# A change to a kernel

A Trainium2 kernel in raw Bass for eight cores. Each change is traced through the code before it is run; then its result is given, and at the end why.

## The inputs

From the reference program:

~~~python
D_MODEL = 1024
BATCH = 8
SEQ = 2048
DEPTH = 1
D_MIX = D_MODEL
N_DN_HEADS = 4
DN_HEAD_DIM = 128
D_DN = N_DN_HEADS * DN_HEAD_DIM
D_SC = D_MIX - D_DN
DN_CONV = 4
SC_CONV = 3
CHUNK = 64
D_FF = 4 * D_MODEL
EPS = 1e-6
D_IN = 4 * D_DN + 2 * N_DN_HEADS + 3 * D_SC
SPLIT_OFFSETS = (3 * D_DN, 4 * D_DN, 4 * D_DN + N_DN_HEADS, 4 * D_DN + 2 * N_DN_HEADS,
                 4 * D_DN + 2 * N_DN_HEADS + D_SC, 4 * D_DN + 2 * N_DN_HEADS + 2 * D_SC)
def setup_inputs(seed: int = 0) -> dict:
    key = jax.random.key(seed)
    ks = jax.random.split(key, 20)
    L, D = DEPTH, D_MODEL
    def nrm(k, shape, scale):
        return jax.random.normal(k, shape, jnp.float32) * scale
    def gain(k, shape):
        return 1.0 + 0.02 * jax.random.normal(k, shape, jnp.float32)
    dt = jnp.exp(jax.random.uniform(ks[9], (L, N_DN_HEADS), jnp.float32,
                                    float(np.log(1e-3)), float(np.log(1e-1))))
    return {
        "x": jax.random.normal(ks[0], (BATCH, SEQ, D), jnp.float32),
        "c": jax.random.normal(ks[1], (BATCH, D), jnp.float32),
        "w_ada": nrm(ks[2], (L, D, 6 * D), 0.5 * D ** -0.5),
        "b_ada": nrm(ks[3], (L, 6 * D), 0.01),
        "pre_mix_norm_w": gain(ks[4], (L, D)),
        "post_mix_norm_w": gain(ks[5], (L, D)),
        "w_in": nrm(ks[6], (L, D, D_IN), D ** -0.5),
        "dn_conv_w": nrm(ks[7], (L, DN_CONV, 3 * D_DN), DN_CONV ** -0.5),
        "dn_a_log": jnp.log(jax.random.uniform(ks[8], (L, N_DN_HEADS), jnp.float32, 1.0, 16.0)),
        "dn_dt_bias": dt + jnp.log(-jnp.expm1(-dt)),
        "dn_norm_w": gain(ks[10], (L, DN_HEAD_DIM)),
        "sc_conv_w": nrm(ks[11], (L, SC_CONV, D_SC), SC_CONV ** -0.5),
        "w_out": nrm(ks[12], (L, D_MIX, D), D_MIX ** -0.5),
        "pre_ffn_norm_w": gain(ks[13], (L, D)),
        "post_ffn_norm_w": gain(ks[14], (L, D)),
        "w_ff1": nrm(ks[15], (L, D, D_FF), D ** -0.5),
        "w_ff2": nrm(ks[16], (L, D_FF, D), D_FF ** -0.5),
    }
~~~

## The kernel

This version passes the check below. Parts that the changes do not touch are left out, as marked.

~~~python
import contextlib
import numpy as np
import ml_dtypes
import concourse.bass as bass
import concourse.mybir as mybir
from concourse.bass_utils import run_bass_kernel_spmd
F32 = mybir.dt.float32
BF16 = mybir.dt.bfloat16
ALU = mybir.AluOpType
AF = mybir.ActivationFunctionType
NCORES = 8
SEQ = 2048
D = 1024
DIN = 3592
NH = 4
DH = 128
DFF = 4096
EPS = 1e-6
NT = SEQ // 128
GT = 4
NGR = NT // GT
GTOK = GT * 128
NEG = -1e9
WIN_C0 = [0, 512, 1024, 1536, 2056, 2568, 3080]
WIN_Q, WIN_Z, WIN_B, WIN_C, WIN_H = 0, 3, 4, 5, 6
GATE_C0 = 2048
TB = 2
NG = NT // TB
NHS = 8
NBLK = NG * 4
NPRE = 4
NACC = 3
DN_STEPS = 25
GATE_STEP = 23
NSET = 3
NPD = 4
START = 0.6
CHAIN = 0.75
def v4(ap):
    return ap.rearrange("p (h n) -> p h n", h=4)
def bc_inner(col4):
    return col4.unsqueeze(2).to_broadcast([128, 4, 128])
def bc_mid(m):
    return m.unsqueeze(1).to_broadcast([128, 4, 128])
class Ticks:
    def __init__(self):
        self.parts = [{}, {}, {}]
        self.now = 0
        self.small = set()
    def room(self, lag):
        while any(self.now + lag + d in self.small for d in (-1, 0, 1)):
            lag += 1
        self.small.add(self.now + lag)
        return lag
    def put(self, part, lag, step):
        self.parts[part].setdefault(self.now + lag, []).append(step)
    def listed(self):
        end = max(max(p) for p in self.parts if p) + 1
        return [s for n in range(end) for p in self.parts for s in p.get(n, [])]
def spread(items, a, b):
    return [(a + (b - a) * (i + 0.5) / len(items), it) for i, it in enumerate(items)]
PE_MARKS = ["gr", "tr", "mk", "kk", "qk", "x0"]
# ... lines 63 to 65 left out
ACT_MARKS = ["egr", "DT", "X0"]
# ... lines 67 to 69 left out
DVE_MARKS = ["kdec", "vtok", "BT", "att", "W0", "Y1", "qke"] + ["Y%d" % _k for _k in range(2, 7)] + ["r", "S", "ov", "on", "onz"]
POOL_MARKS = ["grep", "dg", "pw"]
PE_AT = {m: i + 1 for i, m in enumerate(PE_MARKS)}
ACT_AT = {m: i + 1 for i, m in enumerate(ACT_MARKS)}
DVE_AT = {m: i + 1 for i, m in enumerate(DVE_MARKS)}
POOL_AT = {m: i + 1 for i, m in enumerate(POOL_MARKS)}
PD_FILLS = ["gr", "kk", "qk", "x0"]
# ... lines 77 to 79 left out
PD_FREED = {"gr": ("act", "DT"), "kk": ("dve", "BT"), "qk": ("dve", "att"), "x0": ("act", "X0"),
# ... lines 81 to 83 left out
PD_STEP = {"gr": (1, 3), "kk": (4, 4), "qk": (5, 5), "x0": (6, 6), "s1": (19, 19), "pr": (20, 20), "o": (21, 23), "s3": (21, 21)}
# ... lines 85 to 87 left out
    def __init__(self):
        self.empty = [(b, None) for b in range(NPD)]
        self.held = {}
        self.use = {}
    def step(self, t, k):
        fills = [m for m in PD_FILLS if PD_STEP[m][0] == k]
        if len(fills) > len(self.empty):
            return False
        for m in fills:
            b, was = self.empty.pop(0)
            self.use[(t, m)] = (b, was)
            self.held[(t, m)] = b
        for m in PD_FILLS:
            if PD_STEP[m][1] == k:
                self.empty.append((self.held.pop((t, m)), (t, m)))
        return True
def order_a():
# ... lines 105 to 141 left out
    def ln_group(g, at, gap):
        for p in range(2):
            t0 = g * GT + 2 * p
            base = at + p * 4 * gap
            for a in range(2):
                for k in range(3):
                    tk.put(1, base + a * gap + k, ("ln", t0 + a, 0, k))
            tk.put(1, base + 2 * gap + 2, ("ht", t0 // 2, 0, 0))
            tk.put(0, base + 2 * gap + 3, ("ht", t0 // 2, 0, 1))
# ... lines 151 to 170 left out
    for r in range(NGR + 1):
# ... lines 172 to 190 left out
        while units or cur or ada or side or (more and tk.now - t0 < n_tick) or (not more and (ready or min(done) < DN_STEPS)):
            n = tk.now - t0
            if cur:
                half(*cur, 1)
                cur = None
            else:
                due = [x for x in ready if x[0] <= tk.now and r > 1 and conv_at.get((x[1][1] // GT * 4 + 3, 2), tk.now) < tk.now]
# ... lines 198 to 233 left out
OA, PD_USE = order_a()
OB = order_b()
RING = {}
# ... lines 237 to 239 left out
RING_USER = {n: key for key, n in RING.items()}
RING_DONE = {}
# ... lines 242 to 245 left out
PRE_USE = {}
# ... lines 247 to 249 left out
PRE_USER = {n: key for key, n in PRE_USE.items()}
ACC_USE = {}
# ... lines 252 to 254 left out
ACC_USER = {n: key for key, n in ACC_USE.items()}
T0_USE = [(_s[0], _s[1]) for _s in OA if (_s[0] == "ht" and _s[3] == 0) or (_s[0] == "dn" and _s[3] == 24) or (_s[0] == "lnb" and _s[3] == 7 and _s[1] % 2 == 0)]
T1_USE = [(_s[0], _s[1]) for _s in OA if (_s[0] == "ht" and _s[3] == 0) or (_s[0] == "dn" and _s[3] == 2) or (_s[0] == "lnb" and _s[3] == 7 and _s[1] % 2 == 0)]
SM_AT = {}
# ... lines 259 to 261 left out
FF_AT = [("q", 12 * NGR - 1, 0, 2), ("dn", NT - 5, 0, 22), [s for s in OA if s[0] == "sc" and s[2:] == (2, 2)][-1]]
FF_AT.append(max(FF_AT[1], FF_AT[2], key=OA.index))
def build_program():
    nc = bass.Bass("TRN2", target_bir_lowering=False)
    def din(name, shape, dt=F32):
        return nc.dram_tensor(name, list(shape), dt, kind="ExternalInput").ap()
# ... lines 268 to 288 left out
    out_d = nc.dram_tensor("out", [SEQ, D], F32, kind="ExternalOutput").ap()
    st = contextlib.ExitStack()
    with st:
        TOTAL = 212736
        arena_t = st.enter_context(nc.sbuf_tensor("arena", [128, TOTAL // 2], BF16))
        class Arena:
            def __init__(self, base, size):
                self.base, self.size, self.cur = base, size, 0
            def alloc(self, nbytes, dt=BF16):
                nbytes = (nbytes + 15) // 16 * 16
                assert self.cur + nbytes <= self.size, (self.cur, nbytes, self.size)
                off = self.base + self.cur
                self.cur += nbytes
                ap = arena_t[:, off // 2:(off + nbytes) // 2]
                return ap.bitcast(F32) if dt == F32 else ap
        P_SZ, R1_SZ, R3_SZ, A_SZ = 16 * 1024, 64 * 1024, 34 * 1024, 64 * 1024
        BS_SZ = TOTAL - (P_SZ + R1_SZ + R3_SZ + A_SZ)
        R1_BASE, R3_BASE, A_BASE, BS_BASE = P_SZ, P_SZ + R1_SZ, P_SZ + R1_SZ + R3_SZ, P_SZ + R1_SZ + R3_SZ + A_SZ
        AP_ = Arena(0, P_SZ)
        R1 = arena_t[:, R1_BASE // 2:R3_BASE // 2]
        R3 = arena_t[:, R3_BASE // 2:A_BASE // 2]
        RA = arena_t[:, A_BASE // 2:BS_BASE // 2]
        WIN_BYTES = 8 * DIN * 2
        A1t = Arena(R1_BASE + WIN_BYTES, R1_SZ - WIN_BYTES)
        AA = Arena(A_BASE, A_SZ)
# ... lines 314 to 316 left out
        pbanks = [st.enter_context(nc.psum_tensor("pb%d" % i, [128, 512], F32)) for i in range(6)]
        pbanks = [t[:, :] for t in pbanks]
        ptbs = [st.enter_context(nc.psum_tensor("ptb%d" % i, [128, 1024], BF16)) for i in range(2)]
        ptbs = [t[:, :] for t in ptbs]
        PD = pbanks[2:6]
# ... lines 322 to 338 left out
        nwc = smallc[:, 60:61]
        cwt = AP_.alloc(12 * 4 * 4, F32).rearrange("p (c j) -> p c j", c=12)
        scwt = AP_.alloc(4 * 3 * 4, F32).rearrange("p (c j) -> p c j", c=4)
        modc = AP_.alloc(4 * 8 * 4, F32).rearrange("p (v k) -> p v k", v=4)
# ... lines 343 to 354 left out
        yT = o17[:, :, 0:SEQ]
        qkvT = [AA.alloc(12 * GTOK * 2).rearrange("p (c n) -> p c n", c=12)]
        hT3 = AA.alloc(8 * GTOK * 2).rearrange("p (k n) -> p k n", k=8)
        hTs = [ocatT[:, :, (g + 1) * GTOK:(g + 2) * GTOK] for g in range(NGR - 1)] + [hT3]
        wst2 = [hT3, wout_r[:, 4096:8192].rearrange("p (k n) -> p k n", k=8)]
        xin2 = wout_r[:, 2048:4096].bitcast(F32)
        PREB = (GTOK + 3) * 4
        PRE = [AA.alloc(PREB, F32) for _ in range(2)]
        ACC = [AA.alloc(GTOK * 4, F32) for _ in range(2)]
        late_r = AA.alloc(12 * GTOK * 2)
        qkvT.append(late_r.rearrange("p (c n) -> p c n", c=12))
        Sst = AA.alloc(2048, F32)
        XN = [ABt.alloc(2048) for _ in range(2)]
        xin = ABt.alloc(4096, F32)
        PRE.append(ABt.alloc(PREB, F32))
        PRE.append(A1t.alloc(PREB, F32))
        ACC.append(A1t.alloc(GTOK * 4, F32))
        SQ_r = A1t.alloc(2 * GTOK * 2)
        SQ = SQ_r.rearrange("p (c n) -> p c n", c=2)
        gx, ax, ss = A1t.alloc(128, F32), A1t.alloc(128, F32), A1t.alloc(128, F32)
        Lk, GG = A1t.alloc(64, F32), A1t.alloc(128, F32)
        class Group:
            def __init__(self):
                self.gl, self.vks = ABs.alloc(128, F32), ABs.alloc(128, F32)
                self.bd, self.egl, self.qeps = ABs.alloc(64, F32), ABs.alloc(64, F32), ABs.alloc(64, F32)
        GRP = [Group(), Group()]
        halo = ABs.alloc(12 * 3 * 4, F32).rearrange("p (c j) -> p c j", c=12)
        halo2 = ABs.alloc(4 * 2 * 4, F32).rearrange("p (c j) -> p c j", c=4)
        SCOL = [ABs.alloc(16, F32) for _ in range(4)]
        class Set:
            def __init__(self):
                self.grep = AA.alloc(2048, F32)
                gb = self.grep.bitcast(BF16)
                self.X = gb[:, 0:512]
                self.Y = self.vn = gb[:, 512:1024]
                self.egr = self.r = AA.alloc(1024)
                self.DT = self.W = AA.alloc(1024)
                self.BT = self.on = AA.alloc(1024)
                self.att = AA.alloc(1024)
                self.kdec = AA.alloc(1024)
                self.oc = ABs.alloc(48, F32)
        set_base = A_BASE + AA.cur
        DNS = [Set() for _ in range(NSET)]
        XE = [late_r[:, i * 2048:(i + 1) * 2048].bitcast(F32) for i in range(3)]
        XE += [Arena(set_base + i * 4096, 4096).alloc(4096, F32) for i in range(5)]
        assert set_base + 5 * 4096 <= A_BASE + AA.cur
        def x_of(t):
            return XE[t] if t < 8 else xin2 if t in (9, 11) else xin
# ... lines 403 to 405 left out
        XB = [None, None, AB2.alloc(4096, F32), AB2.alloc(4096, F32)]
        hidT = [AB2.alloc(NHS * TB * 128 * 2).rearrange("p (k n) -> p k n", k=NHS) for _ in range(2)]
        XB[0], XB[1] = AB2.alloc(4096, F32), AB2.alloc(4096, F32)
        RT = [AB2.alloc(2048, F32) for _ in range(2)]
        BCL = [ABs.alloc(16, F32) for _ in range(2)]
        BCE = [ABs.alloc(16, F32) for _ in range(2)]
        XN2 = [SQ_r, ACC[2].bitcast(BF16), early.bitcast(BF16)]
        ETM = [crep_r.bitcast(F32), masks_r.bitcast(F32)]
        def xn2_of(t):
            return XN2[min(t, 2)]
        def sem(name):
            return st.enter_context(nc.semaphore(name))
        const_in = [sem("const_in%d" % i) for i in range(12)]
        ones_set = sem("ones_set")
        cact_act = sem("cact_act")
        cact_dve = sem("cact_dve")
        coef_pool = sem("coef_pool")
        wst_in = [sem("wst_in%d" % i) for i in range(4)]
        wst2_in = [sem("wst2_in%d" % i) for i in range(2)]
        bst_in = [sem("bst_in%d" % i) for i in range(2)]
        ada_dve = sem("ada_dve")
        win_in = [sem("win_in%d" % i) for i in range(7)]
        gate_in = sem("gate_in")
        wout_in = [sem("wout_in%d" % i) for i in range(2)]
        wout_rdy = sem("wout_rdy")
        ring_pe = sem("ring_pe")
        sm_act = sem("sm_act")
        xe_in = [sem("xe_in%d" % i) for i in range(4)]
        xin_in = [sem("xin_in%d" % i) for i in range(2)]
        ln_act = sem("ln_act")
        ln_pool = sem("ln_pool")
        ht_pe = sem("ht_pe")
        hT_act = sem("hT_act")
        hT_dve = sem("hT_dve")
        halo_set = sem("halo_set")
        pre_head = sem("pre_head")
        pre_act = sem("pre_act")
        tap_act = sem("tap_act")
        conv0, conv1, conv2 = sem("conv0"), sem("conv1"), sem("conv2")
        halo_saved = sem("halo_saved")
        tanh_act = sem("tanh_act")
        qk_dve = sem("qk_dve")
        sq_dve = sem("sq_dve")
        zt_act = sem("zt_act")
        zg_dve = sem("zg_dve")
        sc_act = sem("sc_act")
        pre2_head = sem("pre2_head")
        sc_ch = sem("sc_ch")
        halo2_saved = sem("halo2_saved")
        sc_tap = sem("sc_tap")
        sc_conv0, sc_conv1 = sem("sc_conv0"), sem("sc_conv1")
        sc_dve = sem("sc_dve")
        gb_pool = sem("gb_pool")
        gb_act = sem("gb_act")
        yo_act = sem("yo_act")
        yo_dve = sem("yo_dve")
        s_set = sem("s_set")
        d_pe = [sem("d_pe%d" % i) for i in range(NSET)]
        d_act = [sem("d_act%d" % i) for i in range(NSET)]
        d_dve = [sem("d_dve%d" % i) for i in range(NSET)]
        d_pool = [sem("d_pool%d" % i) for i in range(NSET)]
        ff1_in = [sem("ff1_in%d" % i) for i in range(8)]
        ff2_in = [sem("ff2_in%d" % i) for i in range(8)]
        xb_in = [sem("xb_in%d" % i) for i in range(4)]
        lb_act, lb_dve, lb_pe, lb_pool = sem("lb_act"), sem("lb_dve"), sem("lb_pe"), sem("lb_pool")
# ... lines 471 to 478 left out
        ADA_POS = {0: 1, 1: 0, 3: 3, 4: 2}
        ADA_INC = {0: 1, 1: 2, 2: 2, 3: 1, 4: 2, 5: 2}
        ada_after = np.cumsum([ADA_INC[j // 2] for j in range(12)]).tolist()
        BST_USE = {j: i for i, j in enumerate([4, 5, 10, 11])}
        GBP, GBA = 11, 6
        def ring_done(kind, idx, part):
            return RING_DONE[(kind, idx, part)]
        def ring_bank(kind, idx, part):
            return pbanks[RING[(kind, idx, part)] % 2]
        def pre_of(kind, idx):
            return PRE[PRE_USE[(kind, idx)] % NPRE]
        def acc_of(kind, idx):
            return ACC[ACC_USE[(kind, idx)] % NACC]
        def mark(sems, table, size, t, m):
            return sems[t % NSET], t // NSET * size + table[m]
        def pe_mark(t, m):
            return mark(d_pe, PE_AT, len(PE_MARKS), t, m)
        def act_mark(t, m):
            return mark(d_act, ACT_AT, len(ACT_MARKS), t, m)
        def dve_mark(t, m):
            return mark(d_dve, DVE_AT, len(DVE_MARKS), t, m)
        def pool_mark(t, m):
            return mark(d_pool, POOL_AT, len(POOL_MARKS), t, m)
        def set_bank(t, m):
            return PD[PD_USE[(t, m)][0]]
        def x_landed(eng, t):
            if t < 8:
                eng.wait_ge(xe_in[t // 2], 32)
            elif t in (9, 11):
                eng.wait_ge(xin_in[1], 16 * (t // 2 - 3))
            else:
                eng.wait_ge(xin_in[0], 16 * (t // 2 - 3 if t < 12 else t - 9))
        def heads():
            return [slice(h * 128, (h + 1) * 128) for h in range(NH)]
        def pre_free(eng, kind, idx):
            n = PRE_USE[(kind, idx)]
            if n < NPRE:
                return
            was, j = PRE_USER[n - NPRE]
            if was == "q":
                eng.wait_ge(qk_dve, j + 1)
                eng.wait_ge(halo_saved, j + 1)
            elif was == "z":
                eng.wait_ge(zg_dve, j + 1)
            else:
                eng.wait_ge(sc_conv1, j + 1)
                eng.wait_ge(halo2_saved, j + 1)
        def acc_free(eng, kind, idx):
            n = ACC_USE[(kind, idx)]
            if n < NACC:
                return
            was, j = ACC_USER[n - NACC]
            if was == "q":
                eng.wait_ge(qk_dve, j + 1)
            else:
                eng.wait_ge(sc_dve, j + 1)
        def old_group(eng, g, m):
            if g >= 2:
                for t in range(4 * (g - 2) + 1, 4 * (g - 2) + 4):
                    eng.wait_ge(*dve_mark(t, m))
        def pe_program(pe):
            def fill(kind, idx, part):
                n = RING[(kind, idx, part)]
                if n - 2 < 4:
                    pe.wait_ge(ada_dve, ada_after[n - 2])
                    return pbanks[n % 2]
                was, j, at = RING_USER[n - 2]
                if was == "q":
                    pe.wait_ge(tap_act, j + 1)
                elif was == "z":
                    pe.wait_ge(zg_dve, j + 1)
                elif was == "sc":
                    pe.wait_ge((sc_act, sc_ch, sc_dve)[at], j + 1)
                elif was == "op":
                    pe.wait_ge(yo_dve, 2 * j + at + 1)
                elif was == "ada":
                    pe.wait_ge(ada_dve, ada_after[j])
                else:
                    pe.wait_ge(sm_act, SM_AT[(was, j)])
                return pbanks[n % 2]
            def ada(j, ps):
                stg = wst[j] if j < 4 else wst2[j % 2]
                if j < 4:
                    pe.wait_ge(wst_in[j], 16)
                else:
                    pe.wait_ge(wst2_in[j % 2], 16 * (j // 2 - 1))
                if j // 2 in (2, 5):
                    for kc in range(8):
                        i = pe.matmul(ps, lhsT=crep[:, kc, :], rhs=stg[:, kc, :], start=(kc == 0), stop=(kc == 7))
                else:
                    for fb in range(4):
                        for kc in range(8):
                            i = pe.matmul(ps[:, fb:fb + 1], lhsT=stg[:, kc, fb * 128:(fb + 1) * 128], rhs=cactb[:, kc:kc + 1],
                                          start=(kc == 0), stop=(kc == 7))
                i.then_inc(ring_pe, 1)
            def t_free(uses, n, act_side):
                if n == 0:
                    return
                was, j = uses[n - 1]
                if was == "ht":
                    pe.wait_ge(hT_act if act_side else hT_dve, 4 * (j + 1))
                elif was == "dn":
                    pe.wait_ge(*(act_mark(j, "oc") if act_side else dve_mark(j, "vtok")))
                else:
                    pe.wait_ge(h2_act if act_side else h2_dve, 4)
            def lnb(t):
                pe.wait_ge(lb_act, 2 * t + 2)
                if t >= 2:
                    pe.wait_ge(h2_act, 4 * (t // 2))
                    pe.wait_ge(h2_dve, 4 * (t // 2))
                elif t == 0:
                    t_free(T0_USE, T0_USE.index(("lnb", 0)), True)
                    t_free(T1_USE, T1_USE.index(("lnb", 0)), False)
                for kc in range(8):
                    at = (kc % 4) * 256 + t % 2 * 128
                    i = pe.transpose(ptbs[kc // 4][:, at:at + 128], xn2_of(t)[:, kc * 128:(kc + 1) * 128], ident)
                i.then_inc(lb_pe, 1)
            pe.wait_ge(cact_dve, 13)
            for j in range(4):
                if j >= 2:
                    pe.wait_ge(ada_dve, ada_after[j - 2])
                ada(j, pbanks[j % 2])
            for kind, idx, part, step in OA:
# ... lines 602 to 669 left out
                elif kind == "dn":
# ... lines 671 to 674 left out
                    def bank(m):
                        was = PD_USE[(t, m)][1]
                        if was is not None:
                            eng, at = PD_FREED[was[1]]
                            pe.wait_ge(*(act_mark if eng == "act" else dve_mark)(was[0], at))
                        return set_bank(t, m)
# ... lines 681 to 813 left out
        def act_program(act):
            act.wait_ge(const_in[5], 16)
            act.activation(out=negA, in_=alog, func=AF.Exp).then_inc(cact_act, 1)
            act.wait_ge(const_in[6], 16)
            act.activation(out=cact, in_=ccol, func=AF.Exp, scale=-1.0).then_inc(cact_act, 1)
            def lnb(t, k):
                xb, xn2 = XB[t % 4], xn2_of(t)
                bc = BCL[t % 2]
                if k == 4:
                    act.wait_ge(lb_dve, 5 * t + 5)
                    act.activation(out=xn2, in_=xb, func=AF.Square, accum_out=bc[:, 2:3]).then_inc(lb_act, 1)
                elif k == 6:
                    act.wait_ge(lb_pool, 4 * t + 4)
                    act.activation(out=xn2, in_=xb, func=AF.Identity, scale=bc[:, 3:4]).then_inc(lb_act, 1)
            def h2(g):
                act.wait_ge(lb_pe, TB * (g + 1))
                for kc in range(4):
                    act.activation(out=yT[:, kc, g * 256:(g + 1) * 256], in_=ptbs[0][:, kc * 256:(kc + 1) * 256], func=AF.Identity,
                                   bias=modc[:, 3, kc:kc + 1], scale=modc[:, 2, kc:kc + 1]).then_inc(h2_act, 1)
            for kind, idx, part, step in OA:
                if kind == "ln":
                    sc, xn = SCOL[idx % 4], XN[idx % 2]
                    if step == 0:
                        x_landed(act, idx)
                        if idx >= 2:
                            act.wait_ge(ht_pe, idx // 2)
                        act.activation(out=xn, in_=x_of(idx), func=AF.Square, accum_out=sc[:, 0:1]).then_inc(ln_act, 1)
                    elif step == 2:
                        act.wait_ge(ln_pool, 2 * idx + 2)
                        act.activation(out=xn, in_=x_of(idx), func=AF.Identity, scale=sc[:, 1:2]).then_inc(ln_act, 1)
                elif kind == "ht" and step == 1:
                    g = idx // 2
                    act.wait_ge(ht_pe, idx + 1)
                    if idx == 0:
                        act.wait_ge(ada_dve, ada_after[3])
                    if idx == 6:
                        act.wait_ge(ada_dve, ada_after[11])
                    for kc in range(4):
                        act.activation(out=hTs[g][:, kc, idx % 2 * 256:(idx % 2 + 1) * 256], in_=ptbs[0][:, kc * 256:(kc + 1) * 256], func=AF.Identity,
                                       bias=modc[:, 1, kc:kc + 1], scale=modc[:, 0, kc:kc + 1]).then_inc(hT_act, 1)
                elif kind == "gates":
                    act.wait_ge(ring_pe, ring_done(kind, idx, part))
                    if idx >= 1:
                        act.wait_ge(gb_pool, GBP * (idx - 1) + 9)
                    act.copy(out=gx, in_=ring_bank(kind, idx, part)[:, 0:32]).then_inc(sm_act, 1)
                elif kind == "q":
                    c = idx % 12
                    ps, pre, acc = ring_bank("q", idx, 0), pre_of("q", idx), acc_of("q", idx)
                    if step == 2:
                        act.wait_ge(ring_pe, ring_done(kind, idx, 0))
                        pre_free(act, "q", idx)
                        act.copy(out=pre[:, 3:3 + GTOK], in_=ps).then_inc(pre_act, 1)
                        acc_free(act, "q", idx)
                        if idx == 0:
                            act.wait_ge(cact_dve, 14)
                        act.activation(out=acc, in_=ps, func=AF.Identity, scale=cwt[:, c, 3:4]).then_inc(tap_act, 1)
                    elif step == 6:
                        act.wait_ge(conv2, idx + 1)
                        act.activation(out=pre[:, 0:GTOK], in_=acc, func=AF.Tanh).then_inc(tanh_act, 1)
                elif kind == "ssq" and step == 1:
                    b = idx % 4
                    act.wait_ge(ring_pe, ring_done(kind, idx, part))
                    if idx >= 4:
                        act.wait_ge(gb_pool, GBP * (idx // 4 - 1) + 9)
                    act.copy(out=ss[:, b * 8:b * 8 + 8], in_=ring_bank(kind, idx, part)[:, 0:8]).then_inc(sm_act, 1)
                elif kind == "gb":
                    G = GRP[idx % 2]
                    if step == 1:
                        act.wait_ge(gb_pool, GBP * idx + 5)
                        act.activation(out=ax, in_=ax, func=AF.Exp, scale=-1.0).then_inc(gb_act, 1)
                        act.wait_ge(gb_act, GBA * idx + 1)
                        act.activation(out=ax, in_=ax, func=AF.Ln, bias=1.0).then_inc(gb_act, 1)
                        act.wait_ge(sm_act, SM_AT[("ssq", 4 * idx + 3)])
                        act.activation(out=Lk.rearrange("p (t h) -> p t h", t=4), in_=ss[:, 16:32].rearrange("p (h t) -> p t h", t=4), func=AF.Ln, bias=EPS).then_inc(gb_act, 1)
                        act.wait_ge(gb_act, GBA * idx + 3)
                        old_group(act, idx, "ov")
                        act.activation(out=G.vks.rearrange("p (t c) -> p t c", t=4)[:, :, 4:8], in_=Lk.rearrange("p (t h) -> p t h", t=4), func=AF.Exp, scale=0.5).then_inc(gb_act, 1)
                    elif step == 3:
                        act.wait_ge(ring_pe, ring_done(kind, idx, part))
                        act.copy(out=GG, in_=ring_bank(kind, idx, part)[:, 0:32]).then_inc(sm_act, 1)
                    elif step == 5:
                        act.wait_ge(gb_pool, GBP * idx + GBP)
                        act.activation(out=G.vks.rearrange("p (t c) -> p t c", t=4)[:, :, 0:4], in_=Lk.rearrange("p (t h) -> p t h", t=4), func=AF.Exp).then_inc(gb_act, 1)
                        act.activation(out=G.egl, in_=GG[:, 16:32], func=AF.Exp).then_inc(gb_act, 1)
                elif kind == "z" and step == 2:
                    act.wait_ge(ring_pe, ring_done(kind, idx, part))
                    pre_free(act, "z", idx)
                    act.activation(out=pre_of("z", idx)[:, 0:GTOK], in_=ring_bank("z", idx, 0), func=AF.Tanh, scale=0.5).then_inc(zt_act, 1)
                elif kind == "sc":
                    pre = pre_of("sc", idx)
                    if part == 0 and step == 2:
                        act.wait_ge(ring_pe, ring_done(kind, idx, part))
                        pre_free(act, "sc", idx)
                        act.copy(out=pre[:, 3:3 + GTOK], in_=ring_bank("sc", idx, 0)).then_inc(sc_act, 1)
                    elif part == 1 and step == 3:
                        act.wait_ge(sc_ch, idx + 1)
                        acc_free(act, "sc", idx)
                        if idx == 0:
                            act.wait_ge(const_in[8], 16)
                        act.activation(out=acc_of("sc", idx), in_=pre[:, 3:3 + GTOK], func=AF.Identity, scale=scwt[:, idx % 4, 2:3]).then_inc(sc_tap, 1)
                elif kind == "op" and step == 2:
                    act.wait_ge(ring_pe, ring_done(kind, idx, part))
                    u = 2 * idx + part
                    if u > 0:
                        act.wait_ge(yo_act, u)
                    act.activation(out=junk0, in_=ring_bank("op", idx, part), func=AF.Square, accum_out=ysq[:, u:u + 1]).then_inc(yo_act, 1)
                elif kind == "lnb":
                    lnb(idx, step)
                elif kind == "h2":
                    h2(idx)
                elif kind == "dn":
                    t, g = idx, idx // GT
                    B, G, inc = DNS[t % NSET], GRP[g % 2], d_act[t % NSET]
                    if step == 1:
                        act.wait_ge(*pe_mark(t, "gr"))
                        act.activation(out=B.egr, in_=set_bank(t, "gr"), func=AF.Exp).then_inc(inc, 1)
                    elif step == 3:
                        act.wait_ge(*pe_mark(t, "mk"))
                        act.wait_ge(gb_pool, GBP * g + 10)
                        for h, hs in enumerate(heads()):
                            c = t % GT * 4 + h
                            i = act.activation(out=B.DT[:, hs], in_=set_bank(t, "gr")[:, hs], func=AF.Exp, bias=G.bd[:, c:c + 1])
                        i.then_inc(inc, 1)
                    elif step == 6:
# ... lines 938 to 949 left out
                    elif step == 21:
                        act.wait_ge(*pe_mark(t, "o"))
                        for h, hs in enumerate(heads()):
                            i = act.activation(out=B.on[:, hs], in_=set_bank(t, "o")[:, hs], func=AF.Square, accum_out=B.oc[:, h:h + 1])
                        i.then_inc(inc, 1)
                        act.wait_ge(*dve_mark(t, "S"))
# ... lines 956 to 959 left out
            for kind, i0, i1, i2 in OB:
# ... lines 961 to 964 left out
                elif kind == "ff1":
                    n = i0 * 4 + i1
                    act.wait_ge(f1_pe, n + 1)
                    if n >= 2:
                        act.wait_ge(sqr_dve, n - 1)
                    act.activation(out=RT[n % 2], in_=pbanks[n % 2], func=AF.Relu).then_inc(relu_act, 1)
                elif kind == "epi":
                    g, a = i0, i1
                    t = g * TB + a
                    if i2 == 0:
# ... lines 975 to 977 left out
                        for nh in range(2):
                            act.activation(out=yT[:, 4 * nh:4 * nh + 4, t * 128:(t + 1) * 128], in_=v4(pbanks[2 + 2 * a + nh]), func=AF.Square,
                                           accum_out=BCE[t % 2][:, nh:nh + 1]).then_inc(ep_act, 1)
        def dve_program(dve):
            dve.memset(onesb, 1.0).then_inc(ones_set, 1)
            dve.memset(onesf, 1.0).then_inc(ones_set, 1)
            dve.wait_ge(cact_act, 1)
            dve.tensor_scalar(out=negA, in0=negA, scalar1=-1.0, scalar2=None, op0=ALU.mult).then_inc(cact_dve, 1)
            dve.wait_ge(cact_act, 2)
            dve.tensor_scalar(out=cact, in0=cact, scalar1=1.0, scalar2=None, op0=ALU.add).then_inc(cact_dve, 1)
            dve.wait_ge(cact_dve, 2)
            dve.reciprocal(out=cact, in_=cact).then_inc(cact_dve, 1)
            dve.wait_ge(cact_dve, 3)
            dve.tensor_tensor(out=cact, in0=ccol, in1=cact, op=ALU.mult).then_inc(cact_dve, 1)
            dve.wait_ge(cact_dve, 4)
            dve.tensor_copy(out=cactb, in_=cact).then_inc(cact_dve, 1)
            dve.wait_ge(ones_set, 2)
            for kc in range(8):
                dve.tensor_scalar(out=crep[:, kc, :], in0=onesb, scalar1=cact[:, kc:kc + 1], scalar2=None, op0=ALU.mult).then_inc(cact_dve, 1)
            dve.wait_ge(const_in[7], 16)
            dve.tensor_scalar(out=cwt, in0=cwt, scalar1=0.5, scalar2=None, op0=ALU.mult).then_inc(cact_dve, 1)
            def ada(j, ps):
                vec, half = j // 2, j % 2
                had = ada_after[j] - ADA_INC[vec]
                dve.wait_ge(ring_pe, j + 1 if j < 4 else ring_done("ada", j, 0))
                if vec in (2, 5):
# ... lines 1004 to 1006 left out
                    dve.wait_ge(bst_in[1], 16 * (u + 1))
                    dve.tensor_tensor(out=Gs, in0=ps, in1=Gs, op=ALU.add).then_inc(ada_dve, 1)
                    dve.wait_ge(ada_dve, had + 1)
                    dve.tensor_tensor(out=Gs, in0=Gs, in1=bst, op=ALU.mult).then_inc(ada_dve, 1)
                else:
# ... lines 1012 to 1015 left out
                    dst = modc[:, ci, half * 4:(half + 1) * 4]
                    dve.tensor_tensor(out=dst, in0=ps[:, 0:4], in1=badac[:, vec, half * 4:(half + 1) * 4], op=ALU.add).then_inc(ada_dve, 1)
                    if vec in (1, 4):
                        wn = wnc[:, 0 if vec == 1 else 1, half * 4:(half + 1) * 4]
                        dve.wait_ge(ada_dve, had + 1)
                        dve.scalar_tensor_tensor(out=dst, in0=dst, scalar=1.0, in1=wn, op0=ALU.add, op1=ALU.mult).then_inc(ada_dve, 1)
            def lnb(t, k):
                bc, xb = BCL[t % 2], XB[t % 4]
                tmp = xn2_of(t).bitcast(F32)
                if k == 0:
                    dve.wait_ge(yo_act, 2 * t + 2)
                    if t >= 2:
                        dve.wait_ge(lb_act, 2 * (t - 1))
                    dve.tensor_tensor(out=bc[:, 0:1], in0=ysq[:, 2 * t:2 * t + 1], in1=ysq[:, 2 * t + 1:2 * t + 2], op=ALU.add).then_inc(lb_dve, 1)
                elif k in (2, 3):
                    nh = k - 2
# ... lines 1032 to 1043 left out
                    dve.wait_ge(lb_dve, 5 * t + 2 * nh + 2)
                    dve.tensor_tensor(out=xb[:, hs], in0=xb[:, hs], in1=tmp, op=ALU.add).then_inc(lb_dve, 1)
            def h2(g):
                dve.wait_ge(lb_pe, TB * (g + 1))
                for kc in range(4, 8):
                    dve.tensor_scalar(out=yT[:, kc, g * 256:(g + 1) * 256], in0=ptbs[1][:, (kc - 4) * 256:(kc - 3) * 256],
                                      scalar1=modc[:, 2, kc:kc + 1], scalar2=modc[:, 3, kc:kc + 1], op0=ALU.mult, op1=ALU.add).then_inc(h2_dve, 1)
            for j in range(4):
                ada(j, pbanks[j % 2])
            for kind, idx, part, step in OA:
                if kind == "ht" and step == 1:
                    g = idx // 2
                    dve.wait_ge(ht_pe, idx + 1)
                    if idx == 0:
                        dve.wait_ge(ada_dve, ada_after[3])
                    if idx == 6:
                        dve.wait_ge(ada_dve, ada_after[11])
                    for kc in range(4, 8):
                        dve.tensor_scalar(out=hTs[g][:, kc, idx % 2 * 256:(idx % 2 + 1) * 256], in0=ptbs[1][:, (kc - 4) * 256:(kc - 3) * 256],
                                          scalar1=modc[:, 0, kc:kc + 1], scalar2=modc[:, 1, kc:kc + 1], op0=ALU.mult, op1=ALU.add).then_inc(hT_dve, 1)
                elif kind == "q":
                    g, c = idx // 12, idx % 12
                    if step < 3:
                        continue
                    pre, acc = pre_of("q", idx), acc_of("q", idx)
                    if 3 <= step < 6:
                        j = step - 3
                        if j == 0:
                            dve.wait_ge(tap_act, idx + 1)
                            dve.wait_ge(pre_act, idx + 1)
                            dve.wait_ge(pre_head, idx + 1)
                        else:
                            dve.wait_ge((conv0, conv1)[j - 1], idx + 1)
                        dve.scalar_tensor_tensor(out=acc, in0=pre[:, j:j + GTOK], scalar=cwt[:, c, j:j + 1], in1=acc, op0=ALU.mult, op1=ALU.add).then_inc((conv0, conv1, conv2)[j], 1)
                    elif step == 7:
                        dve.wait_ge(tanh_act, idx + 1)
                        if c == 0 and g >= 2:
                            for t in range(4 * (g - 2), 4 * (g - 2) + 4):
                                dve.wait_ge(*pe_mark(t, "s3"))
                                dve.wait_ge(*dve_mark(t, "r"))
                        dve.scalar_tensor_tensor(out=qkvT[g % 2][:, c, :], in0=pre[:, 0:GTOK], scalar=1.0, in1=acc, op0=ALU.add, op1=ALU.mult).then_inc(qk_dve, 1)
                elif kind == "ssq" and step == 0:
                    g, b = idx // 4, idx % 4
                    dve.wait_ge(qk_dve, g * 12 + 2 * b + 2)
                    if idx >= 1:
                        dve.wait_ge(ring_pe, ring_done("ssq", idx - 1, 0))
                    qq = qkvT[g % 2][:, 2 * b:2 * b + 2, :]
                    dve.tensor_tensor(out=SQ, in0=qq, in1=qq, op=ALU.mult).then_inc(sq_dve, 1)
                elif kind == "z" and step == 3:
                    dve.wait_ge(zt_act, idx + 1)
                    dve.scalar_tensor_tensor(out=ocatT[:, 0:4, idx * 128:(idx + 1) * 128], in0=v4(pre_of("z", idx)[:, 0:GTOK]), scalar=1.0, in1=v4(ring_bank("z", idx, 0)),
                                             op0=ALU.add, op1=ALU.mult).then_inc(zg_dve, 1)
                elif kind == "sc" and step >= 2:
                    c, g = idx % 4, idx // 4
                    if part == 1:
                        pre = pre_of("sc", idx)
                        if step == 2:
                            dve.wait_ge(ring_pe, ring_done(kind, idx, part))
                            dve.wait_ge(sc_act, idx + 1)
                            dve.tensor_tensor(out=pre[:, 3:3 + GTOK], in0=ring_bank("sc", idx, 1), in1=pre[:, 3:3 + GTOK], op=ALU.mult).then_inc(sc_ch, 1)
                        elif step in (4, 5):
                            j = step - 4
                            acc = acc_of("sc", idx)
                            if j == 0:
                                dve.wait_ge(sc_tap, idx + 1)
                                dve.wait_ge(pre2_head, idx + 1)
                            else:
                                dve.wait_ge(sc_conv0, idx + 1)
                            dve.scalar_tensor_tensor(out=acc, in0=pre[:, 1 + j:1 + j + GTOK], scalar=scwt[:, c, j:j + 1], in1=acc, op0=ALU.mult, op1=ALU.add).then_inc((sc_conv0, sc_conv1)[j], 1)
                    elif part == 2:
                        dve.wait_ge(ring_pe, ring_done(kind, idx, part))
                        dve.wait_ge(sc_conv1, idx + 1)
                        dve.tensor_tensor(out=ocatT[:, 4 + c, g * GTOK:(g + 1) * GTOK], in0=ring_bank("sc", idx, 2), in1=acc_of("sc", idx), op=ALU.mult).then_inc(sc_dve, 1)
                elif kind == "op":
                    if step == 0 and idx == 0 and part == 0:
# ... lines 1119 to 1132 left out
                elif kind == "dn":
# ... lines 1134 to 1169 left out
                    elif step == 21:
# ... lines 1171 to 1176 left out
                        for h, hs in enumerate(heads()):
                            c = t % GT * 4 + h
                            i = dve.scalar_tensor_tensor(out=Sst[:, hs], in0=Sst[:, hs], scalar=G.egl[:, c:c + 1], in1=set_bank(t, "s3")[:, hs], op0=ALU.mult, op1=ALU.add)
                        i.then_inc(inc, 1)
                    elif step == 22:
                        dve.wait_ge(*act_mark(t, "sq"))
                        dve.wait_ge(gb_pool, GBP * (g + 1))
                        dve.scalar_tensor_tensor(out=B.oc[:, 4:8], in0=B.oc[:, 0:4], scalar=1.0 / DH, in1=G.qeps[:, t % GT * 4:t % GT * 4 + 4], op0=ALU.mult, op1=ALU.add).then_inc(inc, 1)
                    elif step == 23:
                        dve.wait_ge(*pool_mark(t, "pw"))
# ... lines 1187 to 1190 left out
            for kind, i0, i1, i2 in OB:
# ... lines 1192 to 1203 left out
                elif kind == "epi":
# ... lines 1205 to 1207 left out
                    if i2 == 1:
                        dve.wait_ge(ep_act, 2 * t + 2)
                        dve.tensor_tensor(out=bc[:, 2:3], in0=bc[:, 0:1], in1=bc[:, 1:2], op=ALU.add).then_inc(ep_dve, 1)
                    elif i2 == 3:
                        dve.wait_ge(ep_pool, 2 * t + 2)
                        for nh in range(2):
                            dve.scalar_tensor_tensor(out=ETM[nh], in0=pbanks[2 + 2 * a + nh], scalar=bc[:, 3:4], in1=Gf[:, nh * 512:(nh + 1) * 512], op0=ALU.mult, op1=ALU.mult).then_inc(ep_dve, 1)
                    elif i2 == 4:
                        for nh in range(2):
                            hs = slice(nh * 512, (nh + 1) * 512)
                            dve.wait_ge(ep_dve, 5 * t + 2 + nh)
                            dve.tensor_tensor(out=xb[:, hs], in0=xb[:, hs], in1=ETM[nh], op=ALU.add).then_inc(ep_dve, 1)
        def pool_program(pool):
            for j in range(4):
# ... lines 1222 to 1237 left out
            pool.tensor_copy(out=bias8[:, 0:4], in_=dtb).then_inc(coef_pool, 1)
            pool.wait_ge(cact_dve, 1)
            pool.tensor_copy(out=coef8[:, 0:4], in_=negA).then_inc(coef_pool, 1)
            pool.wait_ge(coef_pool, 7)
            pool.wait_ge(halo_set, 2)
            def root(out, in_, scale, shift, done, before):
                pool.tensor_scalar(out=out, in0=in_, scalar1=scale, scalar2=shift, op0=ALU.mult, op1=ALU.add).then_inc(done, 1)
                pool.wait_ge(done, before + 1)
                pool.tensor_tensor(out=out, in0=out, in1=nhalf[:, 0:1], op=ALU.pow).then_inc(done, 1)
            def lnb(t, k):
                bc = BCL[t % 2]
                if k == 1:
                    pool.wait_ge(lb_dve, 5 * t + 1)
                    root(bc[:, 1:2], bc[:, 0:1], 1.0 / D, EPS, lb_pool, 4 * t)
                elif k == 5:
                    pool.wait_ge(lb_act, 2 * t + 1)
                    root(bc[:, 3:4], bc[:, 2:3], 1.0 / D, EPS, lb_pool, 4 * t + 2)
            def load_ff1(i):
                pool.dma_start(out=ff1_s[i], in_=wff1_d[:, :, i * 512:(i + 1) * 512]).then_inc(ff1_in[i], 16)
            def load_ff2(i):
                pool.dma_start(out=ff2_s[:, i * 4:(i + 1) * 4, :], in_=wff2_d[:, i * 4:(i + 1) * 4, :]).then_inc(ff2_in[i], 16)
            for kind, idx, part, step in OA:
                if kind == "ln" and step == 1:
                    sc = SCOL[idx % 4]
                    pool.wait_ge(ln_act, 2 * idx + 1)
                    root(sc[:, 1:2], sc[:, 0:1], 1.0 / D, EPS, ln_pool, 2 * idx)
                elif kind == "q" and step == 2:
                    c = idx % 12
                    pre = pre_of("q", idx)
                    pre_free(pool, "q", idx)
                    if idx >= 12:
                        pool.wait_ge(halo_saved, idx - 11)
                    pool.tensor_copy(out=pre[:, 0:3], in_=halo[:, c, :]).then_inc(pre_head, 1)
                    pool.wait_ge(pre_act, idx + 1)
                    pool.wait_ge(pre_head, idx + 1)
                    pool.tensor_copy(out=halo[:, c, :], in_=pre[:, GTOK:GTOK + 3]).then_inc(halo_saved, 1)
                elif kind == "sc" and part == 0 and step == 2:
                    c = idx % 4
                    pre_free(pool, "sc", idx)
                    if idx >= 4:
                        pool.wait_ge(halo2_saved, idx - 3)
                    pool.tensor_copy(out=pre_of("sc", idx)[:, 1:3], in_=halo2[:, c, :]).then_inc(pre2_head, 1)
                elif kind == "sc" and part == 1 and step == 3:
                    pool.wait_ge(sc_ch, idx + 1)
                    pool.wait_ge(pre2_head, idx + 1)
                    pool.tensor_copy(out=halo2[:, idx % 4, :], in_=pre_of("sc", idx)[:, GTOK + 1:GTOK + 3]).then_inc(halo2_saved, 1)
                elif kind == "gb":
                    G = GRP[idx % 2]
                    g0 = GBP * idx
                    u8, s8 = gx.rearrange("p (t c) -> p t c", t=4), G.gl.rearrange("p (t c) -> p t c", t=4)
                    th = [128, 4, 8]
                    if step == 0:
                        pool.wait_ge(sm_act, SM_AT[("gates", idx)])
                        if idx >= 1:
                            pool.wait_ge(gb_act, GBA * (idx - 1) + 6)
                        pool.tensor_tensor(out=u8, in0=u8, in1=sgn8.unsqueeze(1).to_broadcast(th), op=ALU.mult).then_inc(gb_pool, 1)
                        pool.wait_ge(gb_pool, g0 + 1)
                        pool.tensor_tensor(out=u8, in0=u8, in1=bias8.unsqueeze(1).to_broadcast(th), op=ALU.add).then_inc(gb_pool, 1)
                        pool.wait_ge(gb_pool, g0 + 2)
                        pool.tensor_scalar(out=ax, in0=gx, scalar1=-1.0, scalar2=0.0, op0=ALU.mult, op1=ALU.max).then_inc(gb_pool, 1)
                        pool.wait_ge(gb_pool, g0 + 3)
                        pool.tensor_scalar(out=gx, in0=gx, scalar1=0.0, scalar2=None, op0=ALU.max).then_inc(gb_pool, 1)
                        pool.wait_ge(gb_pool, g0 + 4)
                        pool.tensor_tensor(out=ax, in0=ax, in1=gx, op=ALU.add).then_inc(gb_pool, 1)
                    elif step == 2:
                        old_group(pool, idx, "ov")
                        pool.wait_ge(gb_act, GBA * idx + 2)
                        pool.wait_ge(gb_pool, g0 + 5)
                        pool.tensor_tensor(out=G.gl, in0=gx, in1=ax, op=ALU.add).then_inc(gb_pool, 1)
                        pool.wait_ge(gb_pool, g0 + 6)
                        pool.tensor_tensor(out=s8, in0=s8, in1=coef8.unsqueeze(1).to_broadcast(th), op=ALU.mult).then_inc(gb_pool, 1)
                        pool.wait_ge(sm_act, SM_AT[("ssq", 4 * idx + 3)])
                        pool.tensor_scalar(out=G.qeps.rearrange("p (t h) -> p t h", t=4), in0=ss[:, 0:16].rearrange("p (h t) -> p t h", t=4),
                                           scalar1=EPS * DH, scalar2=EPS * EPS * DH, op0=ALU.mult, op1=ALU.add).then_inc(gb_pool, 1)
                        pool.wait_ge(gb_act, GBA * idx + 4)
                        pool.wait_ge(gb_pool, g0 + 7)
                        pool.tensor_tensor(out=G.bd.rearrange("p (t h) -> p t h", t=4), in0=s8[:, :, 4:8], in1=Lk.rearrange("p (t h) -> p t h", t=4), op=ALU.subtract).then_inc(gb_pool, 1)
                    elif step == 4:
# ... lines 1316 to 1318 left out
                        pool.wait_ge(gb_pool, g0 + 10)
                        pool.tensor_tensor(out=Lk, in0=G.bd, in1=GG[:, 16:32], op=ALU.add).then_inc(gb_pool, 1)
                elif kind == "ada":
                    if idx < 10:
# ... lines 1323 to 1381 left out
        def sp_program(sp):
            loads = [(ident, identb_d), (tri, tri_d), (masks, masks_d), (nwc, nw_d), (dtb, dtb_d.partition_broadcast(128)),
                     (alog, alog_d.partition_broadcast(128)), (ccol, ccol_d), (cwt, cw_d), (scwt, scw_d), (badac, badac_d), (wnc[:, 0, :], wprec_d), (wnc[:, 1, :], wpreffnc_d)]
            def load_x(t, signal):
                sp.dma_start(out=x_of(t), in_=x_d[t * 128:(t + 1) * 128, :]).then_inc(signal, 16)
# ... lines 1387 to 1398 left out
            def load_b(j):
                vec, half = j // 2, j % 2
                cols = slice(half * 512, (half + 1) * 512)
                sp.dma_start(out=(Gm if vec == 2 else Gf)[:, cols], in_=bada_d[j * 512:(j + 1) * 512].partition_broadcast(128)).then_inc(bst_in[0], 16)
                sp.dma_start(out=bst, in_=(wpost_d if vec == 2 else wpostffn_d)[cols].partition_broadcast(128)).then_inc(bst_in[1], 16)
# ... lines 1404 to 1434 left out
def _consts():
    i = np.arange(128)
    ident = np.eye(128, dtype=np.float32).astype(ml_dtypes.bfloat16)
    tri = (i[:, None] <= i[None, :]).astype(np.float32)
    m = np.zeros((128, 8, 128), np.float32)
    for k in range(7):
        s = 1 << k
        same = (i[:, None] // (2 * s)) == (i[None, :] // (2 * s))
        low = same & ((i[:, None] % (2 * s)) >= s) & ((i[None, :] % (2 * s)) < s)
        lv = -(low | (i[:, None] == i[None, :])).astype(np.float32)
        m[:, k, :] = lv.T if k == 0 else lv
    m[:, 7, :] = np.where(i[None, :] >= i[:, None], 0.0, NEG)
    return dict(ident_bf=ident, tri=tri, masks=m.astype(ml_dtypes.bfloat16))
def make_in_maps(x, c, w_ada, b_ada, pre_mix_norm_w, post_mix_norm_w, w_in, dn_conv_w, dn_a_log, dn_dt_bias,
# ... lines 1449 to 1471 left out
def kernel(**inputs):
    nc = build_program()
    in_maps = make_in_maps(**inputs)
    res = run_bass_kernel_spmd(nc, in_maps, core_ids=list(range(NCORES)))
    return np.stack([np.asarray(r["out"], dtype=np.float32) for r in res.results], axis=0)
~~~

## The check

Each version is built for the chip and then run in the instruction-level simulator with its race detector on. The run must end, and the outputs must be finite and agree with the reference within bounds. A version can fail by a data race, a semaphore race, a deadlock, NaN or inf, wrong values, a read of memory that it has not written, or a refusal by the build. The simulator fills memory that was never written with NaN and refuses most reads of bytes that still belong to an earlier tile. The race detector takes semaphore waits and drains, with what follows from them, as order. Queue order serves between TensorE's matmuls and transposes, except in the row-tile case below; on another engine it does not order a compute instruction's write after an earlier compute instruction's read, whatever the distance. It also counts as data races, when nothing orders them, two engines on one PSUM bank and 32-partition quadrant, reads included; two matmuls from different row tiles of one tiling mode into one bank and quadrant; and two Pool instructions in which different Q7 cores both read or both write the same 16 partitions, the cores being counted from each operand's start partition. A wait on an engine's compute instruction covers its earlier compute instructions. Most reads of SBUF or PSUM bytes last written under another tensor's name are refused, padding included.

## Change 1, to the kernel above

~~~diff
--- before.py
+++ after.py
@@ -1069,11 +1069,11 @@
                     if 3 <= step < 6:
                         j = step - 3
                         if j == 0:
-                            dve.wait_ge(tap_act, idx + 1)
+                            continue
+                        if j == 1:
                             dve.wait_ge(pre_act, idx + 1)
                             dve.wait_ge(pre_head, idx + 1)
-                        else:
-                            dve.wait_ge((conv0, conv1)[j - 1], idx + 1)
+                        dve.wait_ge((conv0, conv1)[j - 1], idx + 1)
                         dve.scalar_tensor_tensor(out=acc, in0=pre[:, j:j + GTOK], scalar=cwt[:, c, j:j + 1], in1=acc, op0=ALU.mult, op1=ALU.add).then_inc((conv0, conv1, conv2)[j], 1)
                     elif step == 7:
                         dve.wait_ge(tanh_act, idx + 1)
@@ -1271,6 +1271,15 @@
                     pool.wait_ge(pre_act, idx + 1)
                     pool.wait_ge(pre_head, idx + 1)
                     pool.tensor_copy(out=halo[:, c, :], in_=pre[:, GTOK:GTOK + 3]).then_inc(halo_saved, 1)
+                elif kind == "q" and step == 3:
+                    c = idx % 12
+                    pre, acc = pre_of("q", idx), acc_of("q", idx)
+                    pool.wait_ge(tap_act, idx + 1)
+                    pool.wait_ge(pre_act, idx + 1)
+                    pool.wait_ge(pre_head, idx + 1)
+                    if idx == 0:
+                        pool.wait_ge(cact_dve, 14)
+                    pool.scalar_tensor_tensor(out=acc, in0=pre[:, 0:GTOK], scalar=cwt[:, c, 0:1], in1=acc, op0=ALU.mult, op1=ALU.add).then_inc(conv0, 1)
                 elif kind == "sc" and part == 0 and step == 2:
                     c = idx % 4
                     pre_free(pool, "sc", idx)
~~~

### Trace

1. Hunks.
- Hunk 1, DVE, `kind == "q"`, steps 3 to 5. Step 3 (j = 0) becomes `continue`. Step 4 (j = 1) gains the `pre_act` and `pre_head` waits. The `conv0`/`conv1` wait is now taken for j = 1 and 2. The DVE wait on `tap_act` goes. Buffers are `pre`, `acc` and `cwt`.
- Hunk 2, Pool. A new branch for `kind == "q" and step == 3` waits on `tap_act`, `pre_act`, `pre_head` and, once, `cact_dve` 14. It issues one `scalar_tensor_tensor` over `acc`, `pre[:, 0:GTOK]` and `cwt[:, c, 0:1]`, and increments `conv0`.

2. Is every tap still done once? DVE formerly did j = 0, 1, 2 with `pre[:, j:j + GTOK]` and `cwt[:, c, j:j + 1]`. Pool now does j = 0 with `pre[:, 0:GTOK]` and `cwt[:, c, 0:1]`, using the same operators and the same `acc`. ACT still writes tap 3 through `scale=cwt[:, c, 3:4]`. The sum order stays 3, 0, 1, 2, all F32. For idx 0 c is 0; for idx 25 c is 1; for idx 47 c is 11. Both engines derive c from `idx % 12`, so the values are unchanged.

3. Does a step 3 item exist in `OA`, and does Pool reach it? The generator `half` is partly left out, but the old DVE branch did its j = 0 only on a step 3 item, and `conv0` was awaited for every idx, so the items exist. In the Pool chain the new `elif` follows `kind == "q" and step == 2` and precedes the `sc` branches. The printed branches ahead of it test `ln` step 1 and `q` step 2, and neither takes a step 3 item. Closed by the chain's own conditions.

4. Counting `conv0`. Before, DVE gave one increment per idx; now Pool gives one per idx and the DVE tuple `(conv0, conv1, conv2)[j]` never reaches index 0.
- idx 0: Pool makes it 1, DVE step 4 waits for 1.
- idx 25: 26 against `idx + 1` = 26.
- idx 47: 48 against 48.
There is a single incrementing engine. Could the increment of idx + 1 meet the wait of idx early? That would need Pool's later instruction to finish before its earlier one. The Trainium skill's PSUM page gives GpSimd's queue as strict FIFO, and every core takes its share of instruction N before N+1. A later increment therefore cannot stand in for the earlier one.

5. RAW on `acc`. ACT writes `acc` and increments `tap_act`. Pool runs `pool.wait_ge(tap_act, idx + 1)` before its read and write. DVE step 4 waits on `conv0`, so ACT's write is ordered before DVE through Pool. Step 5 waits on `conv1`. The chain ACT, Pool, DVE, DVE has a semaphore at each link.

6. RAW on `pre`. `pre[:, 3:3 + GTOK]` comes from ACT (`pre_act`) and `pre[:, 0:3]` from Pool (`pre_head`). Is Pool's read of its own head copy safe? The Trainium skill's GPSIMD page warns that consecutive Pool instructions are no barrier between the cores. Here `pool.wait_ge(pre_head, idx + 1)` stands before the new read, so that does not arise. DVE repeats both waits at step 4.

7. RAW on `cwt`. DVE halves `cwt` in place and brings `cact_dve` to 14: 5 increments through `cactb`, 8 for `crep`, 1 for `cwt`. The SP load is ordered before that by `const_in[7]`. Pool waits for 14 at idx 0 and, as its waits block its queue, later trips stay behind it. The DVE reads at step 4 follow `conv0`, which follows that wait. No unhalved weight can be read.

8. Reuse of `pre`. Pool now reads `pre[:, 0:GTOK]`; who overwrites it?
- ACT's `Tanh` into `pre[:, 0:GTOK]` waits on `conv2`; conv2 follows conv1, which follows conv0.
- The next user of the slot goes through `pre_free`, which for a `q` owner waits `qk_dve, j + 1`. `qk_dve` follows `tanh_act`, hence also conv0.
Pool's own later head copy passes the same `pre_free`, so its write after the earlier Pool read rests on a semaphore. Ordered.

9. Reuse of `acc`. The slot comes back after NACC = 3 uses. ACT's next write takes `acc_free`: `qk_dve` for a `q` owner, later than conv0. If the earlier owner was `sc`, ACT waited on `sc_dve`, and Pool follows ACT by `tap_act`. `ACC[2]` is also `XN2[1]`, written in `lnb`; DVE has passed `conv0` for every slot owner whose `qk_dve` it issued, and ACT's `lnb` writes follow `lb_dve`. For `ff1` data that may land on this region the waits are left out, but any wait covering the final `qk_dve` read also covers the Pool read.

10. What did the removed `tap_act` wait on DVE protect besides `acc`? It told DVE that ACT had read the ring bank. PE still waits on `tap_act` itself in `fill`, so the bank's reuse is guarded there. DVE gets the same knowledge one step later through `conv0`; its printed ring-bank accesses wait on `ring_pe`, whose fill took that `tap_act` wait. No PSUM operand is added to Pool.

11. Can Pool now stall in a cycle? At step 2 of the same idx Pool already waits `pre_act, idx + 1`, so ACT's prefix up to its copy was already required. The new demand is `acc_free` and the scaled write. For idx 4 with `acc` last held by q 1, ACT needs `qk_dve` 2, a DVE step 7. In the old code DVE step 3 waited on this same `tap_act`, so that step 7 had to precede step 3 of idx 4 on DVE, and in `OA`. The printed cross-engine waits point to the same item or to earlier ones in the same list, the new edges go from step 2 to 3 and from 3 to 4, so they run forward. The lines of `order_a` and some `dn` branches are left out; the printed lines give no cycle.

12. Pool core partitions. `acc`, `pre` and `cwt` all span 128 partitions from 0. Core k touches 16k to 16k + 15 for every operand, and the Pool copies beside it (`halo`, head) do likewise. No two different cores meet in one 16-partition block.

13. Is the operand form legal on Pool? All operands are F32 in SBUF, with a [128, 1] F32 pointer scalar and in-place output over the same pattern. GpSimd is barred from PSUM, which is not used here. Yet the other printed Pool arithmetic is `tensor_scalar` with immediates, `tensor_tensor` and `tensor_copy`; no printed Pool line uses `scalar_tensor_tensor` or a pointer scalar. The Trainium skill does not say whether the Pool engine takes this instruction. The question stays open, and it is the one route to a refusal by the build.

14. Weighing. Values, counts, reuse and wait direction hold on the printed lines. The riskiest new access is Pool's read-modify-write of `acc`, closed by `pool.wait_ge(tap_act, idx + 1)` before it and `dve.wait_ge((conv0, conv1)[j - 1], idx + 1)` after it. The remaining doubt is a build refusal of this instruction on Pool, which would come before any run. With no printed line against it, the forecast is a pass with considerable reserve.

Verdict before the run: it passes the check (chance of passing: 59 in 100).

### Result

The version was refused by the build.

~~~text
ValueError: I-13192: Engine Pool is invalid for TensorScalarPtr instruction. Must be DVE. A scalar_tensor_tensor runs only on the Vector engine (DVE), and the compiler refuses the program. Use nc.vector.scalar_tensor_tensor
  line 1482, in kernel: nc = build_program()
  line 1441, in build_program: block.gpsimd(pool_program)
  line 1282, in pool_program: pool.scalar_tensor_tensor(out=acc, in0=pre[:, 0:GTOK], scalar=cwt[:, c, 0:1], in1=acc, op0=ALU.mult, op1=ALU.add).then_inc(conv0, 1)
~~~

## Trying a fix

Step 13 of the trace left this open: it named the Pool `scalar_tensor_tensor` with its `[128, 1]` pointer scalar as the one route to a refusal, and I-13192 refuses Pool for that TensorScalarPtr, at line 1282. The repair tried here uses Pool forms already printed, `tensor_tensor` with a broadcast, and needs a place for the product.

~~~diff
--- before.py
+++ after.py
@@ -443,4 +443,5 @@
         tap_act = sem("tap_act")
         conv0, conv1, conv2 = sem("conv0"), sem("conv1"), sem("conv2")
+        tap_pool = sem("tap_pool")
         halo_saved = sem("halo_saved")
         tanh_act = sem("tanh_act")
@@ -1067,13 +1068,13 @@
                         continue
                     pre, acc = pre_of("q", idx), acc_of("q", idx)
-                    if 3 <= step < 6:
-                        j = step - 3
-                        if j == 0:
-                            continue
+                    if 3 <= step < 5:
+                        j = step - 2
                         if j == 1:
+                            dve.wait_ge(tap_act, idx + 1)
                             dve.wait_ge(pre_act, idx + 1)
                             dve.wait_ge(pre_head, idx + 1)
-                        dve.wait_ge((conv0, conv1)[j - 1], idx + 1)
-                        dve.scalar_tensor_tensor(out=acc, in0=pre[:, j:j + GTOK], scalar=cwt[:, c, j:j + 1], in1=acc, op0=ALU.mult, op1=ALU.add).then_inc((conv0, conv1, conv2)[j], 1)
+                        else:
+                            dve.wait_ge(conv0, idx + 1)
+                        dve.scalar_tensor_tensor(out=acc, in0=pre[:, j:j + GTOK], scalar=cwt[:, c, j:j + 1], in1=acc, op0=ALU.mult, op1=ALU.add).then_inc((conv0, conv1)[j - 1], 1)
                     elif step == 7:
                         dve.wait_ge(tanh_act, idx + 1)
@@ -1272,5 +1273,5 @@
                     pool.wait_ge(pre_head, idx + 1)
                     pool.tensor_copy(out=halo[:, c, :], in_=pre[:, GTOK:GTOK + 3]).then_inc(halo_saved, 1)
-                elif kind == "q" and step == 3:
+                elif kind == "q" and step == 5:
                     c = idx % 12
                     pre, acc = pre_of("q", idx), acc_of("q", idx)
@@ -1280,5 +1281,8 @@
                     if idx == 0:
                         pool.wait_ge(cact_dve, 14)
-                    pool.scalar_tensor_tensor(out=acc, in0=pre[:, 0:GTOK], scalar=cwt[:, c, 0:1], in1=acc, op0=ALU.mult, op1=ALU.add).then_inc(conv0, 1)
+                    pool.wait_ge(conv1, idx + 1)
+                    pool.tensor_tensor(out=pre[:, 0:GTOK], in0=pre[:, 0:GTOK], in1=cwt[:, c, 0:1].to_broadcast([128, GTOK]), op=ALU.mult).then_inc(tap_pool, 1)
+                    pool.wait_ge(tap_pool, idx + 1)
+                    pool.tensor_tensor(out=acc, in0=acc, in1=pre[:, 0:GTOK], op=ALU.add).then_inc(conv2, 1)
                 elif kind == "sc" and part == 0 and step == 2:
                     c = idx % 4
~~~

Pool keeps tap 0 as two `tensor_tensor` instructions. It runs last, after `conv1`, so `pre[:, 0:GTOK]` may hold the product: DVE has read it for taps 1 and 2, and the halo copy reads only columns from GTOK up. `tap_pool` orders product before sum, and `conv2` orders both before `Tanh`. The sum order 3, 1, 2, 0 shifts only rounding. New risks are the two-dimensional broadcast on Pool, one more semaphore and Pool's wait at step 5; all look small. Chance of passing: 87 in 100.

The patched version passed the check.

The run confirms that Pool takes the broadcast `tensor_tensor`, that the moved tap 0 races with nothing, and that the values stay within bounds; the patched version was not run on a chip. It cures the fault. It gives up the single instruction and the sum order 3, 0, 1, 2. At step 5 the waits on `tap_act`, `pre_act`, `pre_head` and `cact_dve` repeat what `conv1` carries, as DVE took its taps behind them.

## Why change 1 failed

A `scalar_tensor_tensor` is built only for the Vector engine, whatever its operands and waits. The rule comes from the builder's message. Before the change all three taps made with it, 0 to 2, stood in `dve_program`, and that placement alone kept them legal. The refusal comes while `pool_program` is traced, so no semaphore count, race or value of the failing version was tested.

On a chip. The build refuses this version, so no program exists and nothing reaches a chip.

The trace in hindsight. Step 13 found the point that decided the run but did not settle it, and step 14 drew the wrong forecast from it. Step 13 saw that "no printed Pool line uses `scalar_tensor_tensor` or a pointer scalar"; step 14 then leaned to a pass "With no printed line against it". That treats a missing prohibition as a permission. The printed code pointed the other way: before the change each printed `scalar_tensor_tensor` sits in `dve_program`, while the printed Pool arithmetic is `tensor_scalar`, `tensor_tensor` and `tensor_copy`. This is a warning and not a proof; the rule itself appears only in the message.

Step 13 also put the pointer scalar under doubt. The message blames the `scalar_tensor_tensor` itself, and the patched version hands the weight over as a broadcast tensor operand, so its run says nothing about a pointer scalar on Pool. Step 9 argued about the `ff1` reuse partly from left-out waits. The count in step 7 is right (5 + 8 + 1 = 14), and so are those in step 4, but the build stopped before they mattered. Step 10 says that DVE's printed ring-bank accesses wait on `ring_pe`; the `z` access at step 3 waits on `zt_act` instead, which follows ACT's own `ring_pe` wait, so the slip did not change the ordering.

To carry over. When an instruction moves to another engine, settle first whether that engine takes that instruction; a `scalar_tensor_tensor` builds only on DVE, and semaphore tracing cannot rescue one placed on Pool.
